# A change to a kernel

A Trainium2 kernel in Tile for eight cores. Each change is traced through the code before it is run; then its result is given, and at the end why.

## The inputs

From the reference program:

~~~python
D_MODEL = 1024
BATCH = 1
SEQ = 1024
DEPTH = 1
CHUNK = 64
Q_BLOCK = 128
HEAD_DIM = 64
MIX_WIDTH = D_MODEL
A_WIDTH = MIX_WIDTH // 2
B_WIDTH = MIX_WIDTH - A_WIDTH
A_HEADS = A_WIDTH // HEAD_DIM
B_HEADS = B_WIDTH // HEAD_DIM
KV_LATENT = 128
IDX_HEADS = 4
IDX_DIM = 32
TOPK_MAX = 256
NUM_BUCKETS = 32
MAX_DISTANCE = 128
ROPE_BASE = 10000.0
RMS_EPS = 1e-6
GN_EPS = 1e-5
FFN_HIDDEN = ((-(-(8 * D_MODEL) // 3) + 255) // 256) * 256
IN_SIZES = [A_WIDTH, KV_LATENT, IDX_HEADS * IDX_DIM, IDX_DIM, IDX_HEADS,
            B_WIDTH, B_WIDTH, B_WIDTH, B_WIDTH]
IN_WIDTH = sum(IN_SIZES)
IN_OFFSETS = [int(o) for o in np.cumsum(IN_SIZES)[:-1]]
kernel_name = "hybrid_dsa_retention_chunk_causal"
_drawn_inputs = setup_float32
def setup_float32(seed: int = 0) -> dict:
    key = jax.random.key(0)
    ks = jax.random.split(key, 20)
    f32 = jnp.float32
    def nrm(k, shape, fan_in):
        return jax.random.normal(k, shape, f32) * fan_in ** -0.5
    def gain(k, shape):
        return 1.0 + 0.02 * jax.random.normal(k, shape, f32)
    return {
        "x": jax.random.normal(ks[0], (BATCH, SEQ, D_MODEL), f32),
        "norm1_w": gain(ks[1], (DEPTH, D_MODEL)),
        "w_in": nrm(ks[2], (DEPTH, D_MODEL, IN_WIDTH), D_MODEL),
        "q_norm_w": gain(ks[3], (DEPTH, HEAD_DIM)),
        "k_norm_w": gain(ks[4], (DEPTH, HEAD_DIM)),
        "kv_norm_w": gain(ks[5], (DEPTH, KV_LATENT)),
        "w_uk": nrm(ks[6], (DEPTH, KV_LATENT, HEAD_DIM), KV_LATENT),
        "w_uv": nrm(ks[7], (DEPTH, KV_LATENT, HEAD_DIM), KV_LATENT),
        "rel_bias": 0.1 * jax.random.normal(ks[8], (NUM_BUCKETS, A_HEADS), f32),
        "ret_gn_w": gain(ks[9], (DEPTH, B_WIDTH)),
        "ret_gn_b": 0.02 * jax.random.normal(ks[10], (DEPTH, B_WIDTH), f32),
        "w_out": nrm(ks[11], (DEPTH, MIX_WIDTH, D_MODEL), MIX_WIDTH),
        "norm2_w": gain(ks[12], (DEPTH, D_MODEL)),
        "w_gate": nrm(ks[13], (DEPTH, D_MODEL, FFN_HIDDEN), D_MODEL),
        "w_up": nrm(ks[14], (DEPTH, D_MODEL, FFN_HIDDEN), D_MODEL),
        "w_down": nrm(ks[15], (DEPTH, FFN_HIDDEN, D_MODEL), FFN_HIDDEN),
    }
def setup_float32(seed=0):
    import zlib
    import numpy as np
    out = dict(_drawn_inputs(seed))
    spreads = {}
    factors = {'q_norm_w': 8.0,
     'k_norm_w': 8.0,
     'kv_norm_w': 8.0,
     'rel_bias': 8.0,
     'ret_gn_w': 31.586,
     'ret_gn_b': 29.857,
     'norm2_w': 13.065}
    for name, (base, spread) in spreads.items():
        noise = np.random.default_rng([zlib.crc32(name.encode()), seed]).standard_normal(out[name].shape)
        drawn = base * np.exp(spread * noise) if base else spread * noise
        out[name] = __import__('jax').numpy.asarray(drawn.astype(out[name].dtype))
    for name, factor in factors.items():
        out[name] = (out[name] * factor).astype(out[name].dtype)
    return out
def setup_inputs():
    return {k: jnp.asarray(v).astype(jnp.bfloat16) for k, v in setup_float32(0).items()}
~~~

## The kernel

This version passes the check below. Parts that the changes do not touch are left out, as marked.

~~~python
import numpy as np
import ml_dtypes
import concourse.bass as bass
import concourse.tile as tile
from concourse import mybir
A = mybir.AluOpType
F = mybir.ActivationFunctionType
AX = mybir.AxisListType
f32 = mybir.dt.float32
bf16 = mybir.dt.bfloat16
RG = [list(range(8))]
EPS = 1e-6
GN_EPS = 1e-5
NEG = -1.0e30
BAD = -1.0e9
RAMP = 0.9e-24
NPASS = 9
NF = 2816
def input_shard_spec():
    return {"x": (None, ("core_a", "core_b", "hbm"), None)}
def _tables():
    p = np.arange(128)
# ... lines 23 to 26 left out
    per = np.zeros((1024, 144), np.float32)
# ... lines 28 to 49 left out
    ident = np.eye(128)
    i = np.arange(128)
    D = np.zeros((128, 8, 128))
    for h in range(8):
        D[:, h] = np.where(i[None] >= p[:, None], np.exp((i[None] - p[:, None]).clip(0) * lg[h]), 0) / 8.0
    QD = np.zeros((128, 4, 128))
    for pr in range(4):
        QD[:, pr] = np.exp((i[None] + 1) * lg[2 * pr + p // 64][:, None])
    cb = np.concatenate([ident, ident[::-1], D.reshape(128, -1), QD.reshape(128, -1), np.kron(np.eye(2), np.eye(64) - 1 / 64)], 1).astype(ml_dtypes.bfloat16)
# ... lines 59 to 69 left out
def kernel(tc, ins, outs):
    nc = tc.nc
    V, S, G, T, SP = nc.vector, nc.scalar, nc.gpsimd, nc.tensor, nc.sync
# ... lines 73 to 75 left out
    cb_d = nc.inline_tensor(cb_np, name="t_cb")
    oh_d = nc.inline_tensor(oh_np, name="t_oh")
    tb_d = nc.dram_tensor("t_bias", [8, 768], bf16, kind="Internal")
    w_in = ins["w_in"][0].rearrange("(k p) n -> p k n", p=128)
    w_out = ins["w_out"][0].rearrange("(k p) n -> p k n", p=128)
    w_g = ins["w_gate"][0].rearrange("(k p) n -> p k n", p=128)
    w_u = ins["w_up"][0].rearrange("(k p) n -> p k n", p=128)
    w_d = ins["w_down"][0].rearrange("(k p) n -> p k n", p=128)
    def bvec(name, n):
        ap = ins[name]
        return bass.AP(ap.tensor if hasattr(ap, "tensor") else ap, 0, [[0, 128], [1, n]])
    def dep(a, b, sync=True):
        tc.add_manual_dep(
            a.ins, b.ins.name,
            mybir.DependencyInfo(
                mybir.DependencyClass.Sync if sync else mybir.DependencyClass.NoSync,
                mybir.DependencyReason.DATA), reason="order")
    with tc.sbuf_pool(name="wbig", bufs=1) as WP, tc.sbuf_pool(name="per", bufs=1) as P, \
            tc.sbuf_pool(name="wk", bufs=2) as K, tc.psum_pool(name="ps", bufs=1) as PS:
        def pa(name):
            return PS.tile([128, 1024], f32, name=name, tag="A", bufs=2)
        def pb(name, shape, dt=f32):
            return PS.tile(shape, dt, name=name, tag="B", bufs=2)
        def pr_(name, shape, dt=f32):
            return PS.tile(shape, dt, name=name, tag="R", bufs=2)
        NT = [(0, 512), (512, 1024), (1024, 1536), (1536, 2048), (2048, 2560), (2560, 2816)]
        U0 = 45632
        O0 = U0 + 45056
        WIN = WP.tile([128, 8, 2852], bf16, name="WIN", offset=0)
        WOUT = WP.tile([128, 8, 1024], bf16, name="WOUT", offset=O0)
        WU = [WP.tile([128, 8, b - a], bf16, name="WU%d" % i, offset=U0 + i * 8192) for i, (a, b) in enumerate(NT)]
        WG = [WP.tile([128, 8, b - a], bf16, name="WG%d" % i, offset=i * 8192) for i, (a, b) in enumerate(NT)]
        WD = [WP.tile([128, min(4, 22 - 4 * j), 1024], bf16, name="WD%d" % j, offset=(j // 2) * 8192 + (U0 if j % 2 else 0))
              for j in range(6)]
        LB = WP.tile([128, 8, 1024], bf16, name="LB", offset=U0 + 24576)
        PC = [(0, 512), (512, 768), (768, 896), (896, 1024)]
        EVO = [WP.tile([128, 8, b - a], bf16, name="EVO%d" % i, offset=O0 + a * 16) for i, (a, b) in enumerate(PC)]
        with tc.manual_schedule(engines={mybir.EngineType.PE, mybir.EngineType.Activation, mybir.EngineType.DVE, mybir.EngineType.Pool}):
            def rsq(out, in0, add, tmp, n=1):
                V.tensor_scalar(out=tmp, in0=in0, scalar1=add, scalar2=None, op0=A.add)
                G.tensor_tensor(out=out, in0=tmp, in1=mh[:, 0:n], op=A.pow)
            last = [None]
            def ld(out, in_, gate=None):
                d = SP.dma_start(out=out, in_=in_)
                if last[0] is not None:
                    dep(d, last[0], False)
                if gate is not None:
                    dep(d, gate)
                last[0] = d
                return d
            def ldw(src, a, b, gate=None):
                return ld(WIN[:, :, a:b], src[:, :, a:b], gate)
            x = P.tile([128, 1024], bf16, name="x")
            ld(x[:], ins["x"][0])
            cb = P.tile([128, 1920], bf16, name="cb")
            cbi = P.tile([128, 128], bf16, name="cbi")
            S.dma_start(out=cbi[:], in_=cb_d[:, 0:128])
            vec = P.tile([8, 128], bf16, name="vec")
            vec2 = P.tile([9, 128], bf16, name="vec2")
# ... lines 135 to 137 left out
            wz = K.tile([128, 512], bf16, name="wz", tag="pe")
            V.memset(wz[:], 0.0)
            mh = P.tile([128, 8], f32, name="mh")
            V.memset(mh[:], -0.5)
            act0 = P.tile([128, 1], f32, name="act0")
            S.activation(out=act0[:], in_=mh[:, 0:1], func=F.Exp)
            ldw(w_in, 512, 804)
            wkv = P.tile([128, 128], bf16, name="wkv")
# ... lines 146 to 148 left out
            per = P.tile([128, 144], f32, name="per")
            ld(per[:], per_d[bass.ds(pid_sp * 128, 128), :])
            base = K.tile([128, 1024], f32, name="base", tag="sc")
            ld(base[:], base_d[bass.ds(pid_sp * 128, 128), :])
            ldw(w_in, 0, 512)
            knw = P.tile([128, 64], bf16, name="knw")
            ld(knw[:], bvec("k_norm_w", 64))
            rb = P.tile([32, 8], bf16, name="rb")
            ld(rb[:], ins["rel_bias"][:, :])
            oh = K.tile([32, 768], bf16, name="oh", tag="zf2")
            ld(oh[:], oh_d[:, :])
            qnw = P.tile([128, 64], bf16, name="qnw")
# ... lines 161 to 167 left out
            EVIK = P.tile([96, 15, 128], bf16, name="EVIK", tag="evik")
            EVK = P.tile([128, 15, 194], bf16, name="EVK", tag="evk")
            EVU = P.tile([128, 8, 256], bf16, name="EVU", tag="evu")
            ones = P.tile([128, 128], bf16, name="ones")
            G.memset(EVIK[:, 0:7, :], 0.0)
            G.memset(EVK[:, 0:7, :], 0.0)
            skv = P.tile([128, 194], bf16, name="skv")
            kaug = P.tile([128, 128], bf16, name="kaug")
            qaug = P.tile([128, 8, 128], bf16, name="qaug")
# ... lines 177 to 182 left out
            pid0 = P.tile([128, 1], f32, name="pid0")
            V.tensor_copy(out=pid0[:], in_=mh[:, bass.ds(pid_v, 1)])
            tt = P.tile([128, 2 * NPASS + 2], f32, name="tt")
            ab = P.tile([128, 2 * NPASS + 2], f32, name="ab")
            pm2 = P.tile([128, 2 * NPASS], f32, name="pm2")
# ... lines 188 to 194 left out
            junk = K.tile([128, 1024], bf16, name="junk", tag="junk", bufs=1)
            st = P.tile([128, 64], f32, name="st")
# ... lines 197 to 203 left out
            nv = P.tile([128, 8], f32, name="nv")
# ... lines 205 to 210 left out
            hi = [P.tile([128, 2, 128], bf16, name="hi%d" % k) for k in range(4)]
            lo = [P.tile([128, 2, 128], bf16, name="lo%d" % k) for k in range(4)]
            xtfs = [K.tile([128, 2, 128], f32, name="xtf%d" % k, tag=("rt1", "rt2")[k % 2]) for k in range(4)]
            def x_scale(k):
                V.tensor_tensor(out=xtfs[k][:], in0=pxt[k // 2][:, 2 * (k % 2):2 * (k % 2) + 2, :],
                                in1=nv[:, 2 * k:2 * k + 2].unsqueeze(2).to_broadcast([128, 2, 128]), op=A.mult)
                S.copy(out=hi[k][:], in_=xtfs[k][:])
            def x_low(k, e):
                e.tensor_tensor(out=lo[k][:], in0=xtfs[k][:], in1=hi[k][:], op=A.subtract)
# ... lines 220 to 227 left out
            def xs(k, both=True):
                return ([hi[k // 2][:, k % 2, :], lo[k // 2][:, k % 2, :]] if both else [hi[k // 2][:, k % 2, :]])
            pvec2 = pb("pvec2", [128, 9], bf16)
            T.transpose(pvec2[:], vec2[:], ident[0:9, 0:9])
            nv2 = P.tile([128, 9], f32, name="nv2")
# ... lines 233 to 240 left out
            ikaug = P.tile([128, 96], bf16, name="ikaug")
            S.activation(out=ikaug[:, 0:64].rearrange("p (a b) -> p a b", a=2), in_=zi[:, 128:160].unsqueeze(1).to_broadcast([128, 2, 32]),
                         func=F.Copy, scale=rstd)
            cth = P.tile([128, 2, 128], bf16, name="cth")
# ... lines 245 to 247 left out
            csq = P.tile([128, 128], bf16, name="csq")
            S.activation(out=csq[:], in_=pct[:], func=F.Square, scale=128.0 ** -0.5)
            ziq = P.tile([128, 164], f32, name="ziq")
            S.copy(out=ziq[:], in_=zi[:])
            iqaug = P.tile([128, 4, 96], bf16, name="iqaug")
# ... lines 253 to 257 left out
            sik = P.tile([96, 128], bf16, name="sik")
            V.tensor_copy(out=sik[:], in_=pik[:])
            with tc.collective(replica_groups=RG, shared_outs=[EVIK[:], EVK[:]], sems=2) as cc:
                s0, s1_ = cc.sems
                i0 = cc.remote_dma_broadcast_einops(EVIK[:, 7:15, :], sik[:], remote_sem=s0, repeat="R p f -> S p R f")
                trig0 = cc.last_trigger
                pkv = pr_("pkv", [128, 132])
                T.matmul(pkv[:, 128:129], lhsT=csq[:], rhs=ones[:, 0:1], start=True, stop=True)
                T.matmul(pkv[:, 0:128], lhsT=cth[:, 0, :], rhs=wkv[:], start=True, stop=False)
                T.matmul(pkv[:, 0:128], lhsT=cth[:, 1, :], rhs=wkv[:], start=False, stop=True)
                V.tensor_scalar(out=st[:, 4:5], in0=pkv[:, 128:129], scalar1=epsv, scalar2=EPS, op0=A.add, op1=A.mult)
                S.activation(out=junk[:, 128:192], in_=pkv[:, 0:64], func=F.Square, scale=0.125, accum_out=st[:, 6:7])
                rsq(st[:, 8:9], st[:, 6:7], st[:, 4:5], st[:, 14:15])
                rsq(st[:, 5:6], pkv[:, 128:129], epsv, st[:, 13:14])
                V.tensor_tensor(out=iqaug[:, :, 32:64], in0=iqv, in1=iqaug[:, :, 0:32], op=A.subtract)
                def zmm(ps, a, b, both, ks=range(8)):
                    for k in ks:
                        l = xs(k, both)
                        for i, src in enumerate(l):
                            T.matmul(ps, lhsT=src, rhs=WIN[:, k, a:b], start=(k == 0 and i == 0), stop=(k == 7 and i == len(l) - 1))
                zqa = pa("zqa")[:, 0:256]
                zmm(zqa, 0, 256, True, range(0, 4))
                piq = pb("piq", [96, 4, 128], bf16)
                for h in range(4):
                    T.transpose(piq[:, h, :], iqaug[:, h, :], ident)
                zmm(zqa, 0, 256, True, range(4, 8))
                kq = P.tile([128, 64], f32, name="kq")
                V.scalar_tensor_tensor(out=kq[:], in0=knw[:], scalar=0.125, in1=qnw[:], op0=A.mult, op1=A.mult)
                V.scalar_tensor_tensor(out=kaug[:, 1:65], in0=pkv[:, 0:64], scalar=st[:, 8:9], in1=kq[:], op0=A.mult, op1=A.mult)
                V.scalar_tensor_tensor(out=kaug[:, 65:128], in0=pkv[:, 0:63], scalar=st[:, 8:9], in1=kq[:, 0:63], op0=A.mult, op1=A.mult)
                S.activation(out=skv[:, 128:192], in_=pkv[:, 64:128], func=F.Copy, scale=st[:, 5:6])
                pkt = pr_("pkt", [128, 128], bf16)
                T.transpose(pkt[:], kaug[:], ident)
                V.tensor_copy(out=skv[:, 0:128], in_=pkt[:])
                i1 = cc.remote_dma_broadcast_einops(EVK[:, 7:15, :], skv[:], remote_sem=s1_, repeat="R p f -> S p R f")
                trig1 = cc.last_trigger
                cc.wait_inc(s0, i0, acquire=[EVIK[:]])
                cc.wait_inc(s1_, i1, acquire=[EVK[:]])
            iqT = P.tile([96, 4, 128], bf16, name="iqT", tag="iqT")
            S.copy(out=iqT[:], in_=piq[:])
            iw = ziq[:, 160:164]
            iwp = P.tile([128, 8], f32, name="iwp")
            V.tensor_scalar(out=iwp[:, 0:4], in0=iw, scalar1=0.0, scalar2=None, op0=A.max)
            V.tensor_scalar(out=iwp[:, 4:8], in0=iw, scalar1=0.0, scalar2=None, op0=A.min)
            sT_ = K.tile([8, 768], bf16, name="sT_", tag="zf2")
            def bias_row(a):
                pt = pr_("ptb", [8, 384])
                T.matmul(pt[:], lhsT=rb[:], rhs=oh[:, a:a + 384], start=True, stop=True)
                S.copy(out=sT_[:, a:a + 384], in_=pt[:])
            zqf = K.tile([128, 512], f32, name="zqf", tag="zf")
            S.copy(out=zqf[:, 0:256], in_=zqa)
            bias_row(0)
            bias_row(384)
            zqb_ = pb("zqb_", [128, 256])[:]
            zmm(zqb_, 256, 512, True, range(0, 4))
            kbl = ld(WIN[:, 2:8, 1316:1828], w_in[:, 2:8, 1316:1828], trig0)
            ld(tb_d[:, :], sT_[:])
            vbl = ldw(w_in, 1828, 2340, trig0)
            cbl = ld(cb[:], cb_d[:, :], kbl)
            BQ = P.tile([128, 8, 256], bf16, name="BQ")
            BQl = ld(BQ[:], bass.AP(tb_d[:, :].tensor, 0, [[1, 128], [768, 8], [1, 256]]))
            qbl = ldw(w_in, 804, 1316, vbl)
            gbl = ldw(w_in, 2340, 2852, BQl)
            def mult(e, out, in0, in1):
                e.tensor_tensor(out=out, in0=in0, in1=in1, op=A.mult)
            ikw = P.tile([96, 8, 128], bf16, name="ikw", tag="ikw")
            kw = P.tile([128, 8, 128], bf16, name="kw")
            vw = P.tile([128, 8, 66], bf16, name="vw", tag="vw")
            kwf = kw[:].rearrange("p a b -> p (a b)")
            ikwf = ikw[:].rearrange("p a b -> p (a b)")
            ss = P.tile([128, 64], f32, name="ss")
            qs = P.tile([128, 24], f32, name="qs")
            qs2 = P.tile([128, 8], f32, name="qs2")
            junk2_ = P.tile([128, 256], bf16, name="junk2_")
            rh = P.tile([128, 1], f32, name="rh")
            cos = P.tile([128, 96], f32, name="cos")
# ... lines 334 to 337 left out
            V.tensor_copy(out=ikw[:], in_=EVIK[:, bass.ds(pid_v, 8), :])
            scs = [base]
            rls = []
            def score_mm(h):
                pd = pa("pd")
                for c in range(2):
                    T.matmul(pd[:, c * 512:(c + 1) * 512], lhsT=iqT[:, h, :], rhs=ikwf[:, c * 512:(c + 1) * 512], start=True, stop=True)
                rl = K.tile([128, 1024], f32, name="rl", tag="f4")
                S.activation(out=rl[:], in_=pd[:], func=F.Relu, accum_out=st[:, 16 + h:17 + h])
                rls.append(rl)
            def score_acc(h):
                s2t = K.tile([128, 1024], f32, name="s2t", tag="sc")
                V.scalar_tensor_tensor(out=s2t[:], in0=rls[h][:], scalar=iw[:, h:h + 1], in1=scs[-1][:], op0=A.mult, op1=A.add)
                scs.append(s2t)
            def q_square(h):
                V.scalar_tensor_tensor(out=junk[:, h * 64:h * 64 + 64], in0=zqf[:, h * 64:h * 64 + 64], scalar=1.0 / 64,
                                       in1=zqf[:, h * 64:h * 64 + 64], op0=A.mult, op1=A.mult, accum_out=qs[:, h:h + 1])
# ... lines 355 to 358 left out
            zmm(zqb_, 256, 512, True, range(4, 8))
            S.copy(out=zqf[:, 256:512], in_=zqb_)
            score_acc(0)
            score_mm(2)
            for h in range(4, 8):
                S.activation(out=junk2_[:, h * 64 - 256:h * 64 - 192], in_=zqf[:, h * 64:h * 64 + 64], func=F.Square, scale=0.125, accum_out=qs2[:, h:h + 1])
# ... lines 365 to 367 left out
            V.tensor_scalar(out=qs[:, 12:16], in0=qs2[:, 4:8], scalar1=epsv, scalar2=None, op0=A.add)
            G.tensor_tensor(out=qs[:, 16:24], in0=qs[:, 8:16], in1=mh[:, 0:8], op=A.pow)
            score_acc(2)
            gnw = P.tile([128, 512], bf16, name="gnw", tag="gnw")
            ld(gnw[:], bvec("ret_gn_w", 512), gbl)
            gnb = P.tile([128, 512], bf16, name="gnb", tag="gnb")
            gnl = ld(gnb[:], bvec("ret_gn_b", 512), gbl)
            prev = [gbl, gnl]
            def ldc(out, in_):
                prev.append(ld(out, in_, prev[-2]))
            for k in (0, 4):
                ldc(WOUT[:, k:k + 4, :], w_out[:, k:k + 4, :])
            for i in (0, 1, 2, 5):
                ldc(WU[i][:], w_u[:, :, NT[i][0]:NT[i][1]])
            V.scalar_tensor_tensor(out=ss[:, 0:4], in0=st[:, 16:20], scalar=1.0, in1=iwp[:, 0:4], op0=A.mult, op1=A.mult, accum_out=ss[:, 8:9])
            V.scalar_tensor_tensor(out=ss[:, 4:8], in0=st[:, 16:20], scalar=1.0, in1=iwp[:, 4:8], op0=A.mult, op1=A.mult, accum_out=ss[:, 9:10])
            score_acc(3)
# ... lines 385 to 389 left out
            zkf = K.tile([128, 512], f32, name="zkf", tag="zk")
# ... lines 391 to 395 left out
            zvb = P.tile([128, 4, 128], bf16, name="zvb", tag="qdT")
            S.copy(out=zvb[:], in_=zvt[:])
            q1 = K.tile([128, 8, 64], f32, name="q1", tag="zf")
            mult(G, q1[:], zqf[:].rearrange("p (h d) -> p h d", h=8), qs[:, 16:24].unsqueeze(2).to_broadcast([128, 8, 64]))
            S.copy(out=qaug[:, :, 1:65], in_=q1[:])
            G.tensor_copy(out=kw[:], in_=EVK[:, bass.ds(pid_g, 8), 0:128])
            G.tensor_tensor(out=qaug[:, :, 65:128], in0=q1[:, :, 0:63], in1=qaug[:, :, 1:64], op=A.subtract)
# ... lines 403 to 405 left out
            u = K.tile([128, 1024], f32, name="u", tag="f4")
            V.tensor_scalar(out=u[:], in0=sc[:], scalar1=gk, scalar2=ng, op0=A.mult, op1=A.max)
            V.scalar_tensor_tensor(out=nmid, in0=mid, scalar=-1.0, in1=invw, op0=A.mult, op1=A.mult)
            sp = K.tile([128, 1024], f32, name="sp", tag="sc")
            V.scalar_tensor_tensor(out=sp[:], in0=u[:], scalar=0.0, in1=sc[:], op0=A.min, op1=A.add)
            V.tensor_scalar(out=nmid1, in0=nmid, scalar1=1.0, scalar2=None, op0=A.add)
            s16 = P.tile([128, 1024], bf16, name="s16", tag="s16")
            V.tensor_scalar(out=s16[:], in0=sp[:], scalar1=invw, scalar2=nmid, op0=A.mult, op1=A.add)
            nsp = K.tile([128, 1024], f32, name="nsp", tag="f4")
            def rot(zsrc, dst, e):
                zz = zsrc.rearrange("p (h t d) -> p h t d", h=8, t=2)
                t1 = K.tile([128, 512], f32, name="t1", tag="zf2")
                t2 = K.tile([128, 512], f32, name="t2", tag="zf2")
                mult(e, t1[:].rearrange("p (a d) -> p a d", d=32), zsrc.rearrange("p (a d) -> p a d", d=32),
                     cos[:, 0:32].unsqueeze(1).to_broadcast([128, 16, 32]))
                mult(e, t2[:].rearrange("p (h t d) -> p h t d", h=8, t=2), zz[:, :, ::-1, :],
                     cos[:, 32:96].rearrange("p (t d) -> p t d", t=2).unsqueeze(1).to_broadcast([128, 8, 2, 32]))
                e.tensor_tensor(out=dst, in0=t1[:], in1=t2[:], op=A.add)
            def raw(h):
                pl = pa("pl")
                for c in range(2):
                    T.matmul(pl[:, c * 512:(c + 1) * 512], lhsT=qT[h][:], rhs=kwf[:, c * 512:(c + 1) * 512], start=True, stop=(c == 0))
                T.matmul(pl[:, 768:1024], lhsT=flip, rhs=BQ[:, h, :], start=False, stop=True)
                S.copy(out=LB[:, h, :], in_=pl[:])
# ... lines 430 to 432 left out
            vr = P.tile([128, 512], bf16, name="vr", tag="vr")
            S.activation(out=vr[:], in_=pvr[:], func=F.Copy, scale=rstd)
            qT = [P.tile([128, 128], bf16, name="qT%d" % i, tag="qT%d" % i) for i in range(8)]
# ... lines 436 to 440 left out
            krb = P.tile([128, 512], bf16, name="krb", tag="krb")
            rot(zkf[:], krb[:], G)
            kdec = P.tile([128, 512], bf16, name="kdec", tag="kdec")
# ... lines 444 to 446 left out
            zqb = pr_("zqb", [128, 512])
            zmm(zqb[:], 804, 1316, False)
            zqbf = K.tile([128, 512], f32, name="zqbf", tag="zk")
            S.copy(out=zqbf[:], in_=zqb[:])
            ob = P.tile([128, 512], bf16, name="ob", tag="ob")
            qrb = P.tile([128, 512], bf16, name="qrb", tag="qrb")
            rot(zqbf[:], qrb[:], G)
            raw(0)
            raw(1)
# ... lines 456 to 460 left out
            su = P.tile([128, 4, 64], bf16, name="su")
            S.copy(out=su[0:64], in_=pu[0:64, :, 0:64])
            S.copy(out=su[64:128], in_=pu[64:128, :, 64:128])
            with tc.collective(replica_groups=RG, shared_outs=[EVU[:]], sems=1) as cc:
                i2 = cc.remote_dma_broadcast_einops(EVU[:], su[:].rearrange("p a b -> p (a b)"), remote_sem=cc.sems[0], repeat="R p f -> S p R f")
                trig2 = cc.last_trigger
                cc.wait_inc(cc.sems[0], i2, acquire=[EVU[:]])
# ... lines 468 to 476 left out
            ptk = pr_("ptk", [128, 8, 128], bf16)
            for pr in range(4):
                T.transpose(ptk[:, pr, :], krb[:, pr * 128:(pr + 1) * 128], ident)
                T.transpose(ptk[:, 4 + pr, :], qrb[:, pr * 128:(pr + 1) * 128], ident)
            kqT = P.tile([128, 8, 128], bf16, name="kqT", tag="ikw")
            S.copy(out=kqT[:], in_=ptk[:])
            qdT = P.tile([128, 4, 128], bf16, name="qdT", tag="qdT")
            mult(G, qdT[:], kqT[:, 4:8, :], QDt.rearrange("p (a b) -> p a b", a=4))
            mjunk = P.tile([128, 1024], bf16, name="mjunk", tag="mjunk")
# ... lines 486 to 499 left out
            ms = K.tile([128, 1024], f32, name="ms", tag="sc")
            V.scalar_tensor_tensor(out=ms[:], in0=s16[:], scalar=hi_t, in1=nsp[:], op0=A.is_lt, op1=A.mult)
            V.tensor_tensor_reduce(out=ss[:, 36:36 + NPASS], in0=cc_, in1=pen, scale=1.0, scalar=-6.5, op0=A.add, op1=A.max, accum_out=ss[:, 22:23])
            mx8 = P.tile([128, 8], f32, name="mx8")
            V.max(out=mx8[:], in_=ms[:])
            oj = P.tile([128, 8], f32, name="oj")
            V.scalar_tensor_tensor(out=oj[:], in0=per[:, 124:132], scalar=ss[:, 22:23], in1=mx8[:], op0=A.is_equal, op1=A.mult, accum_out=ss[:, 23:24])
            mneg = P.tile([128, 1024], bf16, name="mneg")
            V.tensor_scalar(out=mneg[:], in0=nsp[:], scalar1=ss[:, 23:24], scalar2=NEG, op0=A.is_le, op1=A.mult)
            oa = P.tile([128, 512], bf16, name="oa")
            nmx = P.tile([128, 8], bf16, name="nmx")
            gs = P.tile([128, 40], f32, name="gs")
            pes, pos = [], []
            def rowmax(hs):
                for h in hs:
                    lj = K.tile([128, 1024], bf16, name="lj", tag="junk", bufs=1)
                    V.tensor_tensor_reduce(out=lj[:], in0=LB[:, h, :], in1=mneg[:], scale=1.0, scalar=-3.0e38, op0=A.add, op1=A.max, accum_out=st[:, 48 + h:49 + h])
                h0 = hs[0]
                V.tensor_scalar(out=nmx[:, h0:h0 + len(hs)], in0=st[:, 48 + h0:48 + h0 + len(hs)], scalar1=-1.0, scalar2=None, op0=A.mult)
                pm = (pb if h0 == 0 else pr_)("pm", [1, 2, 128])
                for i, h in enumerate(hs):
                    T.matmul(pm[:, i, :], lhsT=nmx[:, h:h + 1], rhs=ident, start=True, stop=True)
                for i, h in enumerate(hs):
                    S.copy(out=qT[h][0:1, :], in_=pm[:, i, :])
            def logits(h):
                pp = pa("pp")
                for s in range(8):
                    ps = pp[:, s * 128:(s + 1) * 128]
                    T.matmul(ps, lhsT=mneg[:, s * 128:(s + 1) * 128], rhs=ident, start=True, stop=False)
                    if s >= 6:
                        T.matmul(ps, lhsT=BQ[:, h, (s - 6) * 128:(s - 5) * 128], rhs=flip, start=False, stop=False)
                    T.matmul(ps, lhsT=kw[:, s, :], rhs=qT[h][:], start=False, stop=True)
                pe = K.tile([128, 8, 128], bf16, name="pe", tag="pe")
                S.activation(out=pe[:].rearrange("p a b -> p (a b)"), in_=pp[:], func=F.Exp)
                pes.append(pe)
            def pv(h):
                if h % 4 == 0:
                    pos.append(pb("po", [128, 4, 65]))
                for s in range(8):
                    T.matmul(pos[-1][:, h % 4, :], lhsT=pes[h][:, s, :], rhs=vw[:, s, 0:65], start=(s == 0), stop=(s == 7))
            def norm_o(g):
                po = pos[g]
                rc = K.tile([128, 4], f32, name="rc", tag="rc")
                V.reciprocal(out=rc[:], in_=po[:, :, 64])
                V.tensor_tensor(out=oa[:, g * 256:(g + 1) * 256].rearrange("p (h d) -> p h d", h=4), in0=po[:, :, 0:64],
                                in1=rc[:].unsqueeze(2).to_broadcast([128, 4, 64]), op=A.mult)
            rowmax([0])
            rowmax([1])
            logits(0)
            ST = P.tile([128, 16, 128], bf16, name="ST", tag="evk")
            sTf, sTr = ST[:, 0:8, :], ST[:, 8:16, :]
            for i in range(2):
# ... lines 552 to 556 left out
            mult(G, sTr, sTf, Dt.rearrange("p (a c) -> p a c", c=128))
            swu = P.tile([128, 7, 4, 64], bf16, name="swu", tag="evik")
            mult(G, swu[:], EVU[:, 0:7, :].rearrange("p r (a e) -> p r a e", a=4),
                 per[:, 68:96].rearrange("p (r a) -> p r a", r=7).unsqueeze(3).to_broadcast([128, 7, 4, 64]))
# ... lines 561 to 563 left out
            th = K.tile([128, 512], f32, name="th", tag="zf2")
            S.activation(out=th[:], in_=zg[:], func=F.Tanh, scale=rh[:])
            zgh = K.tile([128, 512], f32, name="zgh", tag="zf2")
            S.activation(out=zgh[:], in_=zg[:], func=F.Copy, scale=rh[:])
            sg = K.tile([128, 512], f32, name="sg", tag="zk")
            mult(G, sg[:], th[:], zgh[:])
            sg2 = K.tile([128, 512], f32, name="sg2", tag="zk")
            G.tensor_tensor(out=sg2[:], in0=sg[:], in1=zgh[:], op=A.add)
            sgw = K.tile([128, 512], f32, name="sgw", tag="zf2")
            mult(G, sgw[:], sg2[:], gnw[:])
            sgb = K.tile([128, 512], f32, name="sgb", tag="zf2")
            mult(G, sgb[:], sg2[:], gnb[:])
            logits(2)
            pv(1)
# ... lines 578 to 582 left out
            stt = P.tile([128, 4, 64], bf16, name="stt")
# ... lines 584 to 587 left out
            ys = P.tile([128, 8, 64], f32, name="ys", tag="evu")
            ysq = K.tile([128, 8, 64], f32, name="ysq", tag="zf")
# ... lines 590 to 598 left out
            ysg = K.tile([128, 512], f32, name="ysg", tag="zf")
            mult(G, ysg[:], ys[:].rearrange("p a b -> p (a b)"), sgw[:])
            rowmax([6, 7])
            logits(5)
# ... lines 603 to 607 left out
            oT = [P.tile([128, 4, 128], bf16, name="oT%d" % c, tag="oT%d" % c) for c in range(2)]
            def o_tr(src, c, k0, n):
                pt = pr_("pot", [128, n, 128], bf16)
                for k in range(n):
                    T.transpose(pt[:, k, :], src[:, (k0 + k) * 128:(k0 + k + 1) * 128], ident)
                S.copy(out=oT[c][:, k0:k0 + n, :], in_=pt[:])
# ... lines 614 to 617 left out
            y2 = K.tile([128, 512], f32, name="y2", tag="zf")
# ... lines 619 to 627 left out
            def pxm(c, kk, first=False, last=False):
                for k in kk:
                    T.matmul(px[c][:, 0:512], lhsT=oT[k // 4][:, k % 4, :], rhs=WOUT[:, k, c * 512:(c + 1) * 512],
                             start=(first and k == kk[0]), stop=(last and k == kk[-1]))
# ... lines 632 to 636 left out
            x2 = K.tile([128, 1024], f32, name="x2", tag="sc")
            x2b = P.tile([128, 1024], bf16, name="x2b", tag="s16")
            hT = [P.tile([128, 4, 128], bf16, name="hT%d" % c, tag=("gnb", "vw")[c]) for c in range(2)]
            px2 = []
            for c in range(2):
# ... lines 642 to 646 left out
                if c == 0:
                    pwd = pb("pwd", [128, 512])
                    for i in range(4):
                        T.matmul(pwd[:], lhsT=ident, rhs=WOUT[:, 0, 0:512], start=True, stop=True)
            V.tensor_tensor(out=hT[0][:], in0=px2[0][:], in1=nv2[:, 0:4].unsqueeze(2).to_broadcast([128, 4, 128]), op=A.mult)
            for k in range(4):
                S.activation(out=hT[1][:, k, :], in_=px2[1][:, k, :], func=F.Copy, scale=nv2[:, 4 + k:5 + k])
            junk2 = K.tile([128, 1024], bf16, name="junk2", tag="junk", bufs=1)
# ... lines 655 to 660 left out
            aT = [P.tile([128, 4, 128], bf16, name="aT%d" % i, tag=("krb", "kdec", "vr", "qdT", "iqT", "gnw")[i]) for i in range(6)]
            for i, (a, b) in enumerate(NT):
# ... lines 663 to 670 left out
                if i == 0:
                    dg = K.tile([128, 2, 128], bf16, name="dg", tag="rt1")
                    V.tensor_scalar(out=dg[:, 0, :], in0=ident, scalar1=rstd2, scalar2=None, op0=A.mult)
                    V.scalar_tensor_tensor(out=dg[:, 1, :], in0=ident, scalar=rstd2, in1=dg[:, 0, :], op0=A.mult, op1=A.subtract)
                    pR = PS.tile([128, 128], f32, name="pR", tag="A", bufs=2)
                    for j in range(2):
                        T.matmul(pR[:], lhsT=ones[:], rhs=dg[:, j, :], start=(j == 0), stop=(j == 1))
                    R = P.tile([128, 128], f32, name="R")
                    V.tensor_copy(out=R[:], in_=pR[:])
                Rb = R[:].unsqueeze(1).to_broadcast([128, nb, 128])
                g1 = K.tile([128, 4, 128], f32, name="g1", tag="zf")
                V.tensor_tensor(out=g1[:, 0:nb, :], in0=pg[:, 0:nb, :], in1=Rb, op=A.mult)
                sl_ = K.tile([128, 4, 128], f32, name="sl_", tag="zf2")
                S.activation(out=sl_[:, 0:nb, :], in_=g1[:, 0:nb, :], func=F.Silu)
                slr = K.tile([128, 4, 128], f32, name="slr", tag="zk")
# ... lines 686 to 691 left out
            fin = [P.tile([128, b - a], bf16, name="fin%d" % i, tag=("ob", "fin1", "fin2", "fin3")[i]) for i, (a, b) in enumerate(PC)]
            pf = [PS.tile([128, b - a], f32, name="pf%d" % i, tag=("A", "A", "B", "R")[i], bufs=2) for i, (a, b) in enumerate(PC)]
# ... lines 694 to 708 left out
~~~

## The check

Each version is built for the chip and then run in the instruction-level simulator with its race detector on. The run must end, and the outputs must be finite and agree with the reference within bounds. A version can fail by a data race, a semaphore race, a deadlock, NaN or inf, wrong values, a read of memory that it has not written, or a refusal by the build. The simulator fills memory that was never written with NaN and refuses most reads of bytes that still belong to an earlier tile. Tile gives a tile its slot at its first write; tiles of one tag take their slots in the order in which the code first writes them, while other ready work may be reordered; a deadlock over slots is found when the kernel is built.

## Change 1, to the kernel above

~~~diff
--- before.py
+++ after.py
@@ -171,6 +171,8 @@
             ones = P.tile([128, 128], bf16, name="ones")
             G.memset(EVIK[:, 0:7, :], 0.0)
             G.memset(EVK[:, 0:7, :], 0.0)
+            col1 = tc.collective(replica_groups=RG, shared_outs=[EVIK[:], EVK[:]], sems=2)
+            cc = col1.__enter__()
             skv = P.tile([128, 194], bf16, name="skv")
             kaug = P.tile([128, 128], bf16, name="kaug")
             qaug = P.tile([128, 8, 128], bf16, name="qaug")
@@ -257,44 +259,38 @@
             T.transpose(pik[:], ikaug[:], ident)
             sik = P.tile([96, 128], bf16, name="sik")
             V.tensor_copy(out=sik[:], in_=pik[:])
-            with tc.collective(replica_groups=RG, shared_outs=[EVIK[:], EVK[:]], sems=2) as cc:
-                s0, s1_ = cc.sems
-                i0 = cc.remote_dma_broadcast_einops(EVIK[:, 7:15, :], sik[:], remote_sem=s0, repeat="R p f -> S p R f")
-                trig0 = cc.last_trigger
-                pkv = pr_("pkv", [128, 132])
-                T.matmul(pkv[:, 128:129], lhsT=csq[:], rhs=ones[:, 0:1], start=True, stop=True)
-                T.matmul(pkv[:, 0:128], lhsT=cth[:, 0, :], rhs=wkv[:], start=True, stop=False)
-                T.matmul(pkv[:, 0:128], lhsT=cth[:, 1, :], rhs=wkv[:], start=False, stop=True)
-                V.tensor_scalar(out=st[:, 4:5], in0=pkv[:, 128:129], scalar1=epsv, scalar2=EPS, op0=A.add, op1=A.mult)
-                S.activation(out=junk[:, 128:192], in_=pkv[:, 0:64], func=F.Square, scale=0.125, accum_out=st[:, 6:7])
-                rsq(st[:, 8:9], st[:, 6:7], st[:, 4:5], st[:, 14:15])
-                rsq(st[:, 5:6], pkv[:, 128:129], epsv, st[:, 13:14])
-                V.tensor_tensor(out=iqaug[:, :, 32:64], in0=iqv, in1=iqaug[:, :, 0:32], op=A.subtract)
-                def zmm(ps, a, b, both, ks=range(8)):
-                    for k in ks:
-                        l = xs(k, both)
-                        for i, src in enumerate(l):
-                            T.matmul(ps, lhsT=src, rhs=WIN[:, k, a:b], start=(k == 0 and i == 0), stop=(k == 7 and i == len(l) - 1))
-                zqa = pa("zqa")[:, 0:256]
-                zmm(zqa, 0, 256, True, range(0, 4))
-                piq = pb("piq", [96, 4, 128], bf16)
-                for h in range(4):
-                    T.transpose(piq[:, h, :], iqaug[:, h, :], ident)
-                zmm(zqa, 0, 256, True, range(4, 8))
-                kq = P.tile([128, 64], f32, name="kq")
-                V.scalar_tensor_tensor(out=kq[:], in0=knw[:], scalar=0.125, in1=qnw[:], op0=A.mult, op1=A.mult)
-                V.scalar_tensor_tensor(out=kaug[:, 1:65], in0=pkv[:, 0:64], scalar=st[:, 8:9], in1=kq[:], op0=A.mult, op1=A.mult)
-                V.scalar_tensor_tensor(out=kaug[:, 65:128], in0=pkv[:, 0:63], scalar=st[:, 8:9], in1=kq[:, 0:63], op0=A.mult, op1=A.mult)
-                S.activation(out=skv[:, 128:192], in_=pkv[:, 64:128], func=F.Copy, scale=st[:, 5:6])
-                pkt = pr_("pkt", [128, 128], bf16)
-                T.transpose(pkt[:], kaug[:], ident)
-                V.tensor_copy(out=skv[:, 0:128], in_=pkt[:])
-                i1 = cc.remote_dma_broadcast_einops(EVK[:, 7:15, :], skv[:], remote_sem=s1_, repeat="R p f -> S p R f")
-                trig1 = cc.last_trigger
-                cc.wait_inc(s0, i0, acquire=[EVIK[:]])
-                cc.wait_inc(s1_, i1, acquire=[EVK[:]])
+            s0, s1_ = cc.sems
+            i0 = cc.remote_dma_broadcast_einops(EVIK[:, 7:15, :], sik[:], remote_sem=s0, repeat="R p f -> S p R f")
+            trig0 = cc.last_trigger
+            pkv = pr_("pkv", [128, 132])
+            T.matmul(pkv[:, 128:129], lhsT=csq[:], rhs=ones[:, 0:1], start=True, stop=True)
+            T.matmul(pkv[:, 0:128], lhsT=cth[:, 0, :], rhs=wkv[:], start=True, stop=False)
+            T.matmul(pkv[:, 0:128], lhsT=cth[:, 1, :], rhs=wkv[:], start=False, stop=True)
+            V.tensor_scalar(out=st[:, 4:5], in0=pkv[:, 128:129], scalar1=epsv, scalar2=EPS, op0=A.add, op1=A.mult)
+            S.activation(out=junk[:, 128:192], in_=pkv[:, 0:64], func=F.Square, scale=0.125, accum_out=st[:, 6:7])
+            rsq(st[:, 8:9], st[:, 6:7], st[:, 4:5], st[:, 14:15])
+            rsq(st[:, 5:6], pkv[:, 128:129], epsv, st[:, 13:14])
+            V.tensor_tensor(out=iqaug[:, :, 32:64], in0=iqv, in1=iqaug[:, :, 0:32], op=A.subtract)
+            def zmm(ps, a, b, both, ks=range(8)):
+                for k in ks:
+                    l = xs(k, both)
+                    for i, src in enumerate(l):
+                        T.matmul(ps, lhsT=src, rhs=WIN[:, k, a:b], start=(k == 0 and i == 0), stop=(k == 7 and i == len(l) - 1))
+            zqa = pa("zqa")[:, 0:256]
+            zmm(zqa, 0, 256, True, range(0, 4))
+            piq = pb("piq", [96, 4, 128], bf16)
+            for h in range(4):
+                T.transpose(piq[:, h, :], iqaug[:, h, :], ident)
+            zmm(zqa, 0, 256, True, range(4, 8))
+            kq = P.tile([128, 64], f32, name="kq")
+            V.scalar_tensor_tensor(out=kq[:], in0=knw[:], scalar=0.125, in1=qnw[:], op0=A.mult, op1=A.mult)
+            V.scalar_tensor_tensor(out=kaug[:, 1:65], in0=pkv[:, 0:64], scalar=st[:, 8:9], in1=kq[:], op0=A.mult, op1=A.mult)
+            V.scalar_tensor_tensor(out=kaug[:, 65:128], in0=pkv[:, 0:63], scalar=st[:, 8:9], in1=kq[:, 0:63], op0=A.mult, op1=A.mult)
+            S.activation(out=skv[:, 128:192], in_=pkv[:, 64:128], func=F.Copy, scale=st[:, 5:6])
             iqT = P.tile([96, 4, 128], bf16, name="iqT", tag="iqT")
             S.copy(out=iqT[:], in_=piq[:])
+            ikw = P.tile([96, 8, 128], bf16, name="ikw", tag="ikw")
+            V.tensor_copy(out=ikw[:], in_=EVIK[:, bass.ds(pid_v, 8), :])
             iw = ziq[:, 160:164]
             iwp = P.tile([128, 8], f32, name="iwp")
             V.tensor_scalar(out=iwp[:, 0:4], in0=iw, scalar1=0.0, scalar2=None, op0=A.max)
@@ -306,21 +302,8 @@
                 S.copy(out=sT_[:, a:a + 384], in_=pt[:])
             zqf = K.tile([128, 512], f32, name="zqf", tag="zf")
             S.copy(out=zqf[:, 0:256], in_=zqa)
-            bias_row(0)
-            bias_row(384)
-            zqb_ = pb("zqb_", [128, 256])[:]
-            zmm(zqb_, 256, 512, True, range(0, 4))
-            kbl = ld(WIN[:, 2:8, 1316:1828], w_in[:, 2:8, 1316:1828], trig0)
-            ld(tb_d[:, :], sT_[:])
-            vbl = ldw(w_in, 1828, 2340, trig0)
-            cbl = ld(cb[:], cb_d[:, :], kbl)
-            BQ = P.tile([128, 8, 256], bf16, name="BQ")
-            BQl = ld(BQ[:], bass.AP(tb_d[:, :].tensor, 0, [[1, 128], [768, 8], [1, 256]]))
-            qbl = ldw(w_in, 804, 1316, vbl)
-            gbl = ldw(w_in, 2340, 2852, BQl)
             def mult(e, out, in0, in1):
                 e.tensor_tensor(out=out, in0=in0, in1=in1, op=A.mult)
-            ikw = P.tile([96, 8, 128], bf16, name="ikw", tag="ikw")
             kw = P.tile([128, 8, 128], bf16, name="kw")
             vw = P.tile([128, 8, 66], bf16, name="vw", tag="vw")
             kwf = kw[:].rearrange("p a b -> p (a b)")
@@ -335,7 +318,6 @@
             V.tensor_scalar(out=cos[:, 32:64], in0=per[:, 32:64], scalar1=rstd, scalar2=-1.0, op0=A.mult, op1=A.mult)
             V.tensor_scalar(out=cos[:, 64:96], in0=per[:, 32:64], scalar1=rstd, scalar2=None, op0=A.mult)
             V.tensor_scalar(out=rh[:], in0=rstd, scalar1=0.5, scalar2=None, op0=A.mult)
-            V.tensor_copy(out=ikw[:], in_=EVIK[:, bass.ds(pid_v, 8), :])
             scs = [base]
             rls = []
             def score_mm(h):
@@ -356,17 +338,37 @@
                 q_square(h)
             score_mm(0)
             score_mm(1)
-            zmm(zqb_, 256, 512, True, range(4, 8))
-            S.copy(out=zqf[:, 256:512], in_=zqb_)
+            pkt = pr_("pkt", [128, 128], bf16)
+            T.transpose(pkt[:], kaug[:], ident)
+            V.tensor_copy(out=skv[:, 0:128], in_=pkt[:])
+            i1 = cc.remote_dma_broadcast_einops(EVK[:, 7:15, :], skv[:], remote_sem=s1_, repeat="R p f -> S p R f")
+            trig1 = cc.last_trigger
+            cc.wait_inc(s0, i0, acquire=[EVIK[:]])
+            cc.wait_inc(s1_, i1, acquire=[EVK[:]])
+            col1.__exit__(None, None, None)
+            col2 = tc.collective(replica_groups=RG, shared_outs=[EVU[:]], sems=1)
+            cc2 = col2.__enter__()
+            bias_row(0)
+            bias_row(384)
+            zqb_ = pb("zqb_", [128, 256])[:]
+            zmm(zqb_, 256, 512, True, range(0, 3))
+            kbl = ld(WIN[:, 2:8, 1316:1828], w_in[:, 2:8, 1316:1828], trig0)
+            ld(tb_d[:, :], sT_[:])
+            vbl = ldw(w_in, 1828, 2340, trig0)
+            cbl = ld(cb[:], cb_d[:, :], kbl)
+            BQ = P.tile([128, 8, 256], bf16, name="BQ")
+            BQl = ld(BQ[:], bass.AP(tb_d[:, :].tensor, 0, [[1, 128], [768, 8], [1, 256]]))
+            qbl = ldw(w_in, 804, 1316, vbl)
+            gbl = ldw(w_in, 2340, 2852, BQl)
             score_acc(0)
             score_mm(2)
-            for h in range(4, 8):
-                S.activation(out=junk2_[:, h * 64 - 256:h * 64 - 192], in_=zqf[:, h * 64:h * 64 + 64], func=F.Square, scale=0.125, accum_out=qs2[:, h:h + 1])
+            zmm(zqb_, 256, 512, True, range(3, 8))
             V.tensor_scalar(out=qs[:, 8:12], in0=qs[:, 0:4], scalar1=epsv, scalar2=None, op0=A.add)
             score_acc(1)
             score_mm(3)
-            V.tensor_scalar(out=qs[:, 12:16], in0=qs2[:, 4:8], scalar1=epsv, scalar2=None, op0=A.add)
-            G.tensor_tensor(out=qs[:, 16:24], in0=qs[:, 8:16], in1=mh[:, 0:8], op=A.pow)
+            S.copy(out=zqf[:, 256:512], in_=zqb_)
+            for h in range(4, 8):
+                S.activation(out=junk2_[:, h * 64 - 256:h * 64 - 192], in_=zqf[:, h * 64:h * 64 + 64], func=F.Square, scale=0.125, accum_out=qs2[:, h:h + 1])
             score_acc(2)
             gnw = P.tile([128, 512], bf16, name="gnw", tag="gnw")
             ld(gnw[:], bvec("ret_gn_w", 512), gbl)
@@ -375,12 +377,15 @@
             prev = [gbl, gnl]
             def ldc(out, in_):
                 prev.append(ld(out, in_, prev[-2]))
-            for k in (0, 4):
-                ldc(WOUT[:, k:k + 4, :], w_out[:, k:k + 4, :])
+            for k in (0, 2, 4, 6):
+                ldc(WOUT[:, k:k + 2, :], w_out[:, k:k + 2, :])
             for i in (0, 1, 2, 5):
-                ldc(WU[i][:], w_u[:, :, NT[i][0]:NT[i][1]])
+                for k in (0, 4):
+                    ldc(WU[i][:, k:k + 4, :], w_u[:, k:k + 4, NT[i][0]:NT[i][1]])
             V.scalar_tensor_tensor(out=ss[:, 0:4], in0=st[:, 16:20], scalar=1.0, in1=iwp[:, 0:4], op0=A.mult, op1=A.mult, accum_out=ss[:, 8:9])
             V.scalar_tensor_tensor(out=ss[:, 4:8], in0=st[:, 16:20], scalar=1.0, in1=iwp[:, 4:8], op0=A.mult, op1=A.mult, accum_out=ss[:, 9:10])
+            V.tensor_scalar(out=qs[:, 12:16], in0=qs2[:, 4:8], scalar1=epsv, scalar2=None, op0=A.add)
+            G.tensor_tensor(out=qs[:, 16:24], in0=qs[:, 8:16], in1=mh[:, 0:8], op=A.pow)
             score_acc(3)
             sc = scs[-1]
             V.scalar_tensor_tensor(out=ss[:, 10:14], in0=per[:, 132:136], scalar=ss[:, 8:9], in1=per[:, 140:144], op0=A.mult, op1=A.add)
@@ -398,8 +403,8 @@
             q1 = K.tile([128, 8, 64], f32, name="q1", tag="zf")
             mult(G, q1[:], zqf[:].rearrange("p (h d) -> p h d", h=8), qs[:, 16:24].unsqueeze(2).to_broadcast([128, 8, 64]))
             S.copy(out=qaug[:, :, 1:65], in_=q1[:])
+            G.tensor_tensor(out=qaug[:, :, 65:128], in0=q1[:, :, 0:63], in1=qaug[:, :, 1:64], op=A.subtract)
             G.tensor_copy(out=kw[:], in_=EVK[:, bass.ds(pid_g, 8), 0:128])
-            G.tensor_tensor(out=qaug[:, :, 65:128], in0=q1[:, :, 0:63], in1=qaug[:, :, 1:64], op=A.subtract)
             ng, gk, wid, mid = (ss[:, 14 + i:15 + i] for i in range(4))
             invw, nmid, nmid1 = (ss[:, 18 + i:19 + i] for i in range(3))
             V.reciprocal(out=invw, in_=wid)
@@ -444,6 +449,8 @@
             mult(G, kdec[:].rearrange("p (h d) -> p h d", h=8), krb[:].rearrange("p (h d) -> p h d", h=8),
                  per[:, 100:108].unsqueeze(2).to_broadcast([128, 8, 64]))
             G.tensor_copy(out=vw[:], in_=EVK[:, bass.ds(pid_g, 8), 128:194])
+            raw(0)
+            raw(1)
             zqb = pr_("zqb", [128, 512])
             zmm(zqb[:], 804, 1316, False)
             zqbf = K.tile([128, 512], f32, name="zqbf", tag="zk")
@@ -451,8 +458,6 @@
             ob = P.tile([128, 512], bf16, name="ob", tag="ob")
             qrb = P.tile([128, 512], bf16, name="qrb", tag="qrb")
             rot(zqbf[:], qrb[:], G)
-            raw(0)
-            raw(1)
             S.activation(out=nsp[:], in_=sp[:], func=F.Identity, scale=invw, bias=nmid1)
             raw(2)
             pu = pr_("pu", [128, 4, 128])
@@ -461,10 +466,10 @@
             su = P.tile([128, 4, 64], bf16, name="su")
             S.copy(out=su[0:64], in_=pu[0:64, :, 0:64])
             S.copy(out=su[64:128], in_=pu[64:128, :, 64:128])
-            with tc.collective(replica_groups=RG, shared_outs=[EVU[:]], sems=1) as cc:
-                i2 = cc.remote_dma_broadcast_einops(EVU[:], su[:].rearrange("p a b -> p (a b)"), remote_sem=cc.sems[0], repeat="R p f -> S p R f")
-                trig2 = cc.last_trigger
-                cc.wait_inc(cc.sems[0], i2, acquire=[EVU[:]])
+            i2 = cc2.remote_dma_broadcast_einops(EVU[:], su[:].rearrange("p a b -> p (a b)"), remote_sem=cc2.sems[0], repeat="R p f -> S p R f")
+            trig2 = cc2.last_trigger
+            cc2.wait_inc(cc2.sems[0], i2, acquire=[EVU[:]])
+            col2.__exit__(None, None, None)
             raw(3)
             raw(4)
             zg = pr_("zg", [128, 512])
@@ -474,14 +479,6 @@
             raw(5)
             raw(6)
             raw(7)
-            ptk = pr_("ptk", [128, 8, 128], bf16)
-            for pr in range(4):
-                T.transpose(ptk[:, pr, :], krb[:, pr * 128:(pr + 1) * 128], ident)
-                T.transpose(ptk[:, 4 + pr, :], qrb[:, pr * 128:(pr + 1) * 128], ident)
-            kqT = P.tile([128, 8, 128], bf16, name="kqT", tag="ikw")
-            S.copy(out=kqT[:], in_=ptk[:])
-            qdT = P.tile([128, 4, 128], bf16, name="qdT", tag="qdT")
-            mult(G, qdT[:], kqT[:, 4:8, :], QDt.rearrange("p (a b) -> p a b", a=4))
             mjunk = P.tile([128, 1024], bf16, name="mjunk", tag="mjunk")
             for k in range(NPASS):
                 t = tt[:, k - 1:k] if k else 0.0
@@ -543,24 +540,36 @@
                 V.reciprocal(out=rc[:], in_=po[:, :, 64])
                 V.tensor_tensor(out=oa[:, g * 256:(g + 1) * 256].rearrange("p (h d) -> p h d", h=4), in0=po[:, :, 0:64],
                                 in1=rc[:].unsqueeze(2).to_broadcast([128, 4, 64]), op=A.mult)
-            rowmax([0])
-            rowmax([1])
-            logits(0)
+            swu = P.tile([128, 7, 4, 64], bf16, name="swu", tag="evik")
+            mult(G, swu[:], EVU[:, 0:7, :].rearrange("p r (a e) -> p r a e", a=4),
+                 per[:, 68:96].rearrange("p (r a) -> p r a", r=7).unsqueeze(3).to_broadcast([128, 7, 4, 64]))
             ST = P.tile([128, 16, 128], bf16, name="ST", tag="evk")
             sTf, sTr = ST[:, 0:8, :], ST[:, 8:16, :]
-            for i in range(2):
+            def ret_scores(i):
                 prs = pr_("prs%d" % i, [128, 4, 128])
                 for pr in range(4):
                     sl = slice(64 * i, 64 * i + 64)
                     T.matmul(prs[:, pr, :], lhsT=kqT[sl, pr, :], rhs=kqT[sl, 4 + pr, :], start=True, stop=True)
                 S.copy(out=sTf.rearrange("p (a b) c -> p a b c", b=2)[:, :, i, :], in_=prs[:])
-            mult(G, sTr, sTf, Dt.rearrange("p (a c) -> p a c", c=128))
-            swu = P.tile([128, 7, 4, 64], bf16, name="swu", tag="evik")
-            mult(G, swu[:], EVU[:, 0:7, :].rearrange("p r (a e) -> p r a e", a=4),
-                 per[:, 68:96].rearrange("p (r a) -> p r a", r=7).unsqueeze(3).to_broadcast([128, 7, 4, 64]))
+            rowmax([0])
+            rowmax([1])
+            ptk = pr_("ptk", [128, 8, 128], bf16)
+            for pr in range(4):
+                T.transpose(ptk[:, pr, :], krb[:, pr * 128:(pr + 1) * 128], ident)
+                T.transpose(ptk[:, 4 + pr, :], qrb[:, pr * 128:(pr + 1) * 128], ident)
+            kqT = P.tile([128, 8, 128], bf16, name="kqT", tag="ikw")
+            S.copy(out=kqT[:], in_=ptk[:])
+            qdT = P.tile([128, 4, 128], bf16, name="qdT", tag="qdT")
+            mult(G, qdT[:], kqT[:, 4:8, :], QDt.rearrange("p (a b) -> p a b", a=4))
+            logits(0)
             rowmax([2, 3])
             logits(1)
             pv(0)
+            ret_scores(0)
+            logits(2)
+            pv(1)
+            ret_scores(1)
+            mult(G, sTr, sTf, Dt.rearrange("p (a c) -> p a c", c=128))
             th = K.tile([128, 512], f32, name="th", tag="zf2")
             S.activation(out=th[:], in_=zg[:], func=F.Tanh, scale=rh[:])
             zgh = K.tile([128, 512], f32, name="zgh", tag="zf2")
@@ -573,8 +582,6 @@
             mult(G, sgw[:], sg2[:], gnw[:])
             sgb = K.tile([128, 512], f32, name="sgb", tag="zf2")
             mult(G, sgb[:], sg2[:], gnb[:])
-            logits(2)
-            pv(1)
             logits(3)
             pv(2)
             pst = pr_("pst", [128, 256])
@@ -585,6 +592,7 @@
             rowmax([4, 5])
             logits(4)
             pv(3)
+            logits(5)
             ys = P.tile([128, 8, 64], f32, name="ys", tag="evu")
             ysq = K.tile([128, 8, 64], f32, name="ysq", tag="zf")
             for i in range(2):
@@ -599,7 +607,6 @@
             ysg = K.tile([128, 512], f32, name="ysg", tag="zf")
             mult(G, ysg[:], ys[:].rearrange("p a b -> p (a b)"), sgw[:])
             rowmax([6, 7])
-            logits(5)
             norm_o(0)
             V.tensor_reduce(out=gs[:, 16:24], in_=ysq[:], axis=AX.X, op=A.add)
             rsq(gs[:, 32:40], gs[:, 16:24], GN_EPS, gs[:, 24:32], 8)
@@ -646,11 +653,10 @@
                     T.transpose(px2[c][:, k, :], x2b[:, (4 * c + k) * 128:(4 * c + k + 1) * 128], ident)
                 if c == 0:
                     pwd = pb("pwd", [128, 512])
-                    for i in range(4):
+                    for i in range(2):
                         T.matmul(pwd[:], lhsT=ident, rhs=WOUT[:, 0, 0:512], start=True, stop=True)
             V.tensor_tensor(out=hT[0][:], in0=px2[0][:], in1=nv2[:, 0:4].unsqueeze(2).to_broadcast([128, 4, 128]), op=A.mult)
-            for k in range(4):
-                S.activation(out=hT[1][:, k, :], in_=px2[1][:, k, :], func=F.Copy, scale=nv2[:, 4 + k:5 + k])
+            V.tensor_tensor(out=hT[1][:], in0=px2[1][:], in1=nv2[:, 4:8].unsqueeze(2).to_broadcast([128, 4, 128]), op=A.mult)
             junk2 = K.tile([128, 1024], bf16, name="junk2", tag="junk", bufs=1)
             S.activation(out=junk2[:], in_=x2b[:], func=F.Square, scale=1.0 / 32, accum_out=st[:, 9:10])
             rstd2 = st[:, 11:12]
~~~

### Trace

1. The hunks, in order.
   - Collective one (`shared_outs` EVIK and EVK, 2 semaphores) opens right after the two memsets.
   - The old `with` body is flattened. `pkt`, `skv`, `i1` and both `cc.wait_inc` move down, and `ikw` with its copy from EVIK moves up.
   - The bias rows, first `zqb_` matmuls and the loads kbl to gbl move down.
   - The old `ikw` copy is removed. After `score_mm(1)` come `pkt`, `i1`, the two waits, the exit, and a second collective on EVU.
   - `zqb_` is split 3+5 instead of 4+4, and the `zqf`/`qs` work moves later.
   - WOUT loads become four pieces, and each early WU load becomes two.
   - Two Pool operations swap (`kw`, `qaug`). `raw(0)`, `raw(1)` go before `zqb`. The EVU broadcast uses `cc2`.
   - `ptk`, `kqT`, `qdT` (tags R, ikw, qdT) move after `rowmax([1])`. `swu` moves up, and `ret_scores` is split around `logits(2)`, `pv(1)`.
   - `logits(5)` moves up, there are two warm-up matmuls instead of four, and `hT[1]` becomes one VectorE multiply.

2. The early opening. The local writers of EVIK[:, 0:7] and EVK[:, 0:7] are the two `G.memset` lines just above. Slots 7 to 14 have one writer each, the broadcasts `i0` and `i1`, which come after the opening. The sources are `sik` and `skv`. Columns 128:192 of `skv` are written by ScalarE and 0:128 by VectorE from `pkt`, both before `i1`. Whatever initializes columns 192:194 is in lines left out. Opening early changes no source.

3. The moved EVIK read. Is the data there when VectorE reads it? The line is
   `V.tensor_copy(out=ikw[:], in_=EVIK[:, bass.ds(pid_v, 8), :])`.
   If the register holds core number c, the window is slots c to c+7. For c = 0 it is 0 to 7, with slot 7 filled by the broadcast. For c = 3 it is 3 to 10, with 7 to 10 filled by the broadcast. For c = 7 it is 7 to 14, all filled by the broadcast. The lines giving the register's value are not printed, but an eight-slot window that starts no later than 7 and ends inside 15 slots always includes slot 7, since only slots 0 to 6 are below it. So every such core reads at least one slot filled only by the broadcast `i0`.

4. What orders that read after the arrival? The increments on `s0` come from `i0` on the sending cores. The only printed wait on them is `cc.wait_inc(s0, i0, acquire=[EVIK[:]])`. Before the change that line stood at the end of the `with` body and the copy followed it. Now the copy stands after `S.copy(out=iqT[:], in_=piq[:])`, and the wait comes after `score_mm(1)`, `pkt` and `i1`. VectorE is listed in `manual_schedule`, so the code's sequence on it is kept. The copy is not carried behind the wait.

5. Could an indirect chain cover it? Before the copy, VectorE runs `st[:, 4:5]`, the first half of each `rsq`, `iqaug`, `kq` and the two `kaug` writes. Their inputs are `pkv`, `epsv`, `knw`, `qnw` and results on the same core, and none of these waits for a peer's data. `trig0` marks the sending of the local `sik`, and is used only as a gate for later loads. Even local completion of the sending would say nothing about seven other cores' writes into this core. The Trainium skill, "DMA: Bandwidth & Descriptors", states that data has landed only once the full semaphore increment has arrived. No such wait precedes the copy.

6. Could Tile's tracking supply the missing wait? A dependency on the local instruction `i0` concerns this core's sending instruction. The acquire, which turns `s0` into an ordering for EVIK, lies later in program order, so with respect to the copy it is a later access. It can be held after the read, and cannot hold the read after itself. If some builder rule did defer the copy to that acquire, VectorE would stop before `skv`, `i1` needs `skv`, and the result would be a cycle instead; nothing printed shows such a rule.

7. Consequence in the machine. The remote write into EVIK[:, 7:15] and the VectorE read of `ikw` touch the same bytes with nothing between them. If the read comes first, slot 7 upwards holds unwritten fill. If the data happens to land first, the values are right but the pair remains unordered. VectorE has several dependent operations before the copy, so arrival time decides the bytes and not the race.

8. EVK, for comparison. Its readers are the two Pool copies to `kw` and `vw`. Both remain after `cc.wait_inc(s1_, i1, acquire=[EVK[:]])`, so this half of the collective closes. EVU is likewise written by `i2` and read by `swu` after the `cc2` wait.

9. PSUM tag R. `zg` stays live until `zgh` reads it. Are two slots enough? After `zg` the sequence is `pm` for head 1, `ptk`, `pm` for 2 and 3, `prs0`, `prs1`. Each is emptied by its own ScalarE copy in code order before the next first write, so the second slot passes along. Tag A holds `zqa` until `zqf[:, 0:256]` is copied, which precedes the scores. This closes.

10. Tag pe, two slots: pe0 and pe1 are written, `pv(0)` frees pe0, pe2 takes it, `pv(1)` frees pe1. At `logits(5)`, `pv(3)` has just freed pe3, and pe4 holds the other slot. `qT[5]` row 0 comes from `rowmax([4, 5])`, earlier. This closes too.

11. Remaining places. `raw(0)` writes LB at U0+24576 to U0+40960, while the early WU pieces 0, 1, 2 end at U0+24576 and piece 5 starts at U0+40960, so they do not meet. The split loads cover k 0 to 8 fully. `hT[1]` has one PSUM tensor input and a broadcast SBUF input, legal on VectorE. `kqT` is written before `ret_scores` is called. `zqb_` starts at k = 0 and stops at k = 7 still.

12. Weighing. The one fault is the EVIK read ahead of its semaphore wait, present on any schedule that keeps the code's sequence. An unordered remote write against a local read is forecast as a data race. A read of unwritten bytes is the nearby alternative if the read is examined before the race is reported.

Verdict before the run: it fails with a data race (chance of passing: 5 in 100).

### Result

The version failed with a data race.

~~~text
concourse.bass_interp.WorkerRaceCondition: Worker process crashed during simulation: 3 (exit code 1), 5 (exit code 1), 6 (exit code 1), 8 (exit code 1)
Worker 3 raised bass_rust.RaceCondition: Multi-core race on EVIK_169: prior op issued by core 2, current op issued by core 2 (detected on core 2)
READ(EVIK_169) without proper synchronization with prior op WRITE(EVIK_169) that updates collective_0_88 to 6, but this READ only waited on collective_0_88 >= 0.
Prior Instruction I-325 :  PL RemoteDMABroadcastHostgenTriggerAnt wait:S[monotonic_255]>=R[Pool_monotonic_255_cnt] out=[dt.bfloat16@EVIK_169_set+896:[[1920, 96], [1, 1024]]] in=[dt.bfloat16@sik_323_set:[[128, 96], [1, 128]]] contiguous_bytes=256 remote_sem=101 remote_sem_name=collective_0_88 local_sem_update=SyncUpdate(sync_type='semaphore', id=121, ant_name='DMAHOSTGEN1_88', update_mode='sem-add-imm', update_value=16, update_reg=None) src_stride_d=0 src_stride_i=262144 src_stride_j=0 dst_stride_s=256 dst_stride_i=262144 dst_stride_j=0 dim_i=96 dim_j=1 dst_shared=False cce=0 cce_dtype=0 replic [cut]
Current Instruction I-367 : DVE TensorCopy wait:S[DMAHOSTGEN0_88]>=16 out=[dt.bfloat16@ikw_366_set:[[1024, 96], [1, 1024]]] in=[dt.bfloat16@EVIK_169_set:R[DVE_tmp_2923][[1920, 96], [1, 1024]]]  update:S[DVE_88]++1 layer=timed_kernel
Prior Instruction Traceback:
File "kernel.py", line 263, in kernel
i0 = cc.remote_dma_broadcast_einops(EVIK[:, 7:15, :], sik[:], remote_sem=s0, repeat="R p f -> S p R f")
~~~

## Trying a fix

Step 4 found it: I-367 is the `ikw` copy, waiting for `collective_0_88` >= 0, while I-325 is `i0`, whose write takes it to 6. `cc.wait_inc` only declares the count for later accesses, so its `s0` line must precede the copy; `i1` is not held by it.

~~~diff
--- before.py
+++ after.py
@@ -291,4 +291,5 @@
             S.copy(out=iqT[:], in_=piq[:])
             ikw = P.tile([96, 8, 128], bf16, name="ikw", tag="ikw")
+            cc.wait_inc(s0, i0, acquire=[EVIK[:]])
             V.tensor_copy(out=ikw[:], in_=EVIK[:, bass.ds(pid_v, 8), :])
             iw = ziq[:, 160:164]
@@ -344,5 +345,4 @@
             i1 = cc.remote_dma_broadcast_einops(EVK[:, 7:15, :], skv[:], remote_sem=s1_, repeat="R p f -> S p R f")
             trig1 = cc.last_trigger
-            cc.wait_inc(s0, i0, acquire=[EVIK[:]])
             cc.wait_inc(s1_, i1, acquire=[EVK[:]])
             col1.__exit__(None, None, None)
~~~

The VectorE copy now waits for the full count on `s0`, 16 from eight senders. No cycle forms: each core's `i0` needs only `sik` and the opened collective, while `i1`, through `skv`, comes after the copy. EVK and EVU reads already follow their waits. The remaining risk is a second fault hidden behind this one, in the early opening of `col2`, the moved PSUM tiles of tag R or the left-out lines; none shows in the printed code. Chance of passing: 77 in 100.

The patched version passed the check.

The run confirms that declaring the `s0` count ahead of the `ikw` copy closes the race, and that no second fault showed in this check; the patched version was not run on a chip. The patch cures the fault. Each part of the change stays, with the copy still early and `i1` late; only the declaration moved.

## Why change 1 failed

By default `cc.wait_inc` executes nothing and holds no engine: it makes this core's later accesses of the acquired buffer wait for the count. In the original kernel the declaration at the end of the `with` body preceded the copy and protected it.

On a chip the harm is real, though timing-dependent and not run: the printed wait does not cover the remote arrivals, and the DMA page says data has landed only at the full count, so `ikw` could take bytes from before a peer's push.

The trace in hindsight. The forecast was right. Steps 3 and 4 decided it.

Step 6 is false in "the result would be a cycle instead". `s0` is filled by the `i0` pushes of `sik`, issued before the copy and independent of `skv` and `i1`, and `cc.wait_inc` holds no engine. A copy waiting on `s0` closes no cycle; the patched version makes it wait exactly so, and passes.

Step 3 assumed the value of `pid_v`, whose definition is left out, but that a slot filled by the broadcast is read needs only an in-range window. Step 6 also guessed at the builder. The result settles that doubt: no later declaration deferred the read. Step 11 gives `raw(0)` the byte range of the whole LB tile. `raw(0)` writes only `LB[:, 0, :]`, the 2048 bytes per partition from U0+24576, and the eight `raw` calls together fill the range. The conclusion that LB does not meet the early WU pieces holds. The conclusions of steps 8 to 11 agree with the patched version passing.

To carry over. When a read of a buffer filled by a remote broadcast is moved earlier, or its `cc.wait_inc` is moved later, check that the `cc.wait_inc` whose `acquire=` names that buffer still stands before the read in the code, because it orders only later accesses.
